# A change to a kernel

A Trainium2 kernel in raw Bass. Each change is traced through the code before it is run; then its result is given, and at the end why.

## The inputs

From the reference program:

~~~python
D_MODEL = 1024
BATCH = 1
SEQ = 1024
DEPTH = 1
MEM_LEN = 256
HEAD_DIM = 64
SWA_HEADS = 8
SWA_KV_HEADS = 2
WINDOW = 128
BLOCK = 128
N_BUCKETS = 32
MAX_DISTANCE = 128
GLA_HEADS = 4
GLA_DK = 32
GLA_DV = 64
GLA_RANK = 16
GLA_TAU = 16.0
GLA_CHUNK = 32
MEM_HEADS = 4
D_FF = 2816
EPS = 1e-6
SWA_Q_W = SWA_HEADS * HEAD_DIM
SWA_KV_W = SWA_KV_HEADS * HEAD_DIM
GLA_QK_W = GLA_HEADS * GLA_DK
GLA_V_W = GLA_HEADS * GLA_DV
MEM_Q_W = MEM_HEADS * HEAD_DIM
MIX_W = SWA_Q_W + GLA_V_W + MEM_Q_W
IN_SIZES = (SWA_Q_W, SWA_KV_W, SWA_KV_W, GLA_QK_W, GLA_QK_W, GLA_V_W, GLA_V_W, GLA_RANK, MEM_Q_W)
IN_W = SWA_Q_W + 2 * SWA_KV_W + 2 * GLA_QK_W + 2 * GLA_V_W + GLA_RANK + MEM_Q_W
kernel_name = "hymba_swa_sink_gla_memxattn_macaron"
_drawn_inputs = setup_inputs
def setup_inputs(seed: int = 0) -> dict:
    key = jax.random.key(seed)
    ks = jax.random.split(key, 24)
    L, D = DEPTH, D_MODEL
    return {
        "x": _normal(ks[0], (BATCH, SEQ, D), 1.0),
        "mem": _normal(ks[1], (BATCH, MEM_LEN, D), 1.0),
        "ffn1_norm": _gain(ks[2], (L, D)),
        "ffn1_w_gate": _normal(ks[3], (L, D, D_FF), D ** -0.5),
        "ffn1_w_up": _normal(ks[4], (L, D, D_FF), D ** -0.5),
        "ffn1_w_down": _normal(ks[5], (L, D_FF, D), D_FF ** -0.5),
        "mix_norm": _gain(ks[6], (L, D)),
        "mem_norm": _gain(ks[7], (L, D)),
        "w_in": _normal(ks[8], (L, D, IN_W), D ** -0.5),
        "w_mem_kv": _normal(ks[9], (L, D, 2 * MEM_Q_W), D ** -0.5),
        "swa_q_norm": _gain(ks[10], (L, HEAD_DIM)),
        "swa_k_norm": _gain(ks[11], (L, HEAD_DIM)),
        "swa_sinks": _normal(ks[12], (L, SWA_HEADS), 0.5),
        "rel_bias": _normal(ks[13], (N_BUCKETS, SWA_HEADS), 0.2),
        "gla_w_gate_up": _normal(ks[14], (L, GLA_RANK, GLA_QK_W), GLA_RANK ** -0.5),
        "gla_b_gate": _normal(ks[15], (L, GLA_QK_W), 0.01),
        "gla_out_norm": _gain(ks[16], (L, GLA_DV)),
        "mem_q_norm": _gain(ks[17], (L, HEAD_DIM)),
        "mem_k_norm": _gain(ks[18], (L, HEAD_DIM)),
        "w_out": _normal(ks[19], (L, MIX_W, D), MIX_W ** -0.5),
        "ffn2_norm": _gain(ks[20], (L, D)),
        "ffn2_w_gate": _normal(ks[21], (L, D, D_FF), D ** -0.5),
        "ffn2_w_up": _normal(ks[22], (L, D, D_FF), D ** -0.5),
        "ffn2_w_down": _normal(ks[23], (L, D_FF, D), D_FF ** -0.5),
    }
def setup_inputs(seed=0):
    import zlib
    import numpy as np
    out = dict(_drawn_inputs(seed))
    spreads = {}
    factors = {'mem_norm': 8.0,
     'swa_q_norm': 8.0,
     'swa_k_norm': 8.0,
     'swa_sinks': 64.0,
     'rel_bias': 13.095,
     'gla_b_gate': 43.909,
     'gla_out_norm': 11.306,
     'mem_q_norm': 8.0,
     'mem_k_norm': 8.0,
     'ffn2_norm': 3.103}
    for name, (base, spread) in spreads.items():
        noise = np.random.default_rng([zlib.crc32(name.encode()), seed]).standard_normal(out[name].shape)
        drawn = base * np.exp(spread * noise) if base else spread * noise
        out[name] = __import__('jax').numpy.asarray(drawn.astype(out[name].dtype))
    for name, factor in factors.items():
        out[name] = (out[name] * factor).astype(out[name].dtype)
    return out
~~~

## The kernel

This version passes the check below. Parts that the changes do not touch are left out, as marked.

~~~python
from contextlib import ExitStack
import itertools
import numpy as np
import concourse.bass as bass
from concourse import mybir
F32 = mybir.dt.float32
F32R = mybir.dt.float32r
U8 = mybir.dt.uint8
ALU = mybir.AluOpType
ACT = mybir.ActivationFunctionType
AX = mybir.AxisListType
P = 128
D = 1024
T = 1024
KT = D // P
HALF = 512
NHALF = T // HALF
# ... lines 18 to 20 left out
KB = 1024
EPS = 1e-6
MEM = 256
NB = T // P
HEAD = 64
# ... lines 26 to 32 left out
LEVELS = 8
SPLITS = LEVELS - 1
# ... lines 35 to 50 left out
def build(nc, x_in, mem_in, w_gate1, w_up1, w_down1, w_proj, w_mem, w_out, w_gate2, w_up2, w_down2, gains_in,
# ... lines 52 to 54 left out
    with ctx:
        sb = lambda name, shape, dt=F32: ctx.enter_context(nc.sbuf_tensor(name, shape, dt))
        sem = lambda name: ctx.enter_context(nc.semaphore(name))
# ... lines 58 to 60 left out
        ident = sb("ident", [P, P])
# ... lines 62 to 64 left out
        eps = sb("eps", [P, 1])
# ... lines 66 to 73 left out
        masks = sb("masks", [P, SPLITS, HEAD], U8)
        rstd_tok = sb("rstd_tok", [P, KT + 2])
        places = itertools.count()
        def place(at, *tensors):
            skip = [(f"skip{next(places)}", [P, at // 4], F32)] if at else []
            return phase(*skip, *tensors)[len(skip):]
        xT, hT_hi, hT_lo = place(0, ("xT", [P, KT, T], F32), ("hT_hi", [P, KT, T], F32R), ("hT_lo", [P, KT, T], F32R))
        qg, kg = zip(*[place((48 + 32 * i) * KB, (f"qg{i}", [P, SPLITS, P], F32), (f"kg{i}", [P, SPLITS, P], F32))
# ... lines 82 to 87 stand in the diff
        bias_dram = nc.dram_tensor("bias_dram", (SWA_HEADS * P * ROW,), F32, kind="Internal").ap()
        act_dram = nc.dram_tensor("act_dram", (len(PARTS) * PAIRS * P, HALF), F32, kind="Internal").ap()
        x_dram = nc.dram_tensor("x_dram", (D, T), F32, kind="Internal").ap()
        his, los, raws = ({}, {}), ({}, {}), ({}, {})
        for f, order in enumerate((PARTS, PARTS[4::-1] + PARTS[5:])):
            for c, r in enumerate(order):
                his[f][r], los[f][r] = place((32 + 16 * c) * KB, (f"hi{r}_{f}", [P, KK, HALF], F32R),
                                             (f"lo{r}_{f}", [P, KK, HALF], F32R))
                raws[f][r] = place((40 + 16 * c) * KB, (f"raw{r}_{f}", [P, KK, HALF], F32))[0]
            los[f]["B22"] = place(24 * KB, (f"loB22_head{f}", [P, KK, HALF], F32R))[0]
            his[f]["B12"], los[f]["B12"] = his[f][("T4", "T2")[f]], his[f]["T3"]
        raws[1]["T1"] = place(112 * KB, ("rawT1_first", [P, KK, HALF], F32))[0]
        ring8 = place(196 * KB, ("ring8", [P, 2, HALF], F32R))[0]
        ring, w_raw = place(144 * KB, ("ring", [P, RING, 2, HALF], F32R), ("w_raw", [P, 2, 4, HALF], F32))
        ring_raw = place(144 * KB, ("ring_raw", [P, RING, 2, HALF], F32))[0]
        down_raw = place(144 * KB, ("down_raw", [P, DOWN_RING, 2, HALF], F32))[0]
        down_ring = place(144 * KB, ("down_ring", [P, DOWN_RING, 2, HALF], F32R))[0]
        wd = [dict(zip(("11", "21", "22", "12"), place(32 * KB, *[(f"wd{q}", [P, PAIRS, HALF], F32)
                                                                  for q in ("11", "21", "22", "12")]))),
              dict(zip(("22", "21", "11"), place(46 * KB, *[(f"wd{q}_mirrored", [P, PAIRS, HALF], F32)
                                                            for q in ("22", "21", "11")])))]
        wd12_mirrored = (place(32 * KB, ("wd12_low", [P, 7, HALF], F32))[0],
                         place(112 * KB, ("wd12_high", [P, PAIRS - 7, HALF], F32))[0])
        G11, U11, act11 = place(188 * KB, ("G11", [P, HALF], F32), ("U11", [P, HALF], F32), ("act11", [P, HALF], F32))
        (G12, U12, G22, U22, G21, act22, act21, act12, actT1, actT2, actT3, actT4) = place(0, *[
            (n, [P, HALF], F32) for n in ("G12", "U12", "G22", "U22", "G21", "act22", "act21", "act12",
                                          "actT1", "actT2", "actT3", "actT4")])
        squares = {0: place(128 * KB, ("squares0", [P, KT, HALF], F32))[0],
                   1: place(80 * KB, ("squares1", [P, KT, HALF], F32))[0]}
        rel_bias, bucket_of = place(188 * KB, ("rel_bias", [N_BUCKETS + 1, SWA_HEADS], F32),
                                    ("bucket_of", [N_BUCKETS + 1, ROW], F32))
        bias_row = place(194 * KB, ("bias_row", [SWA_HEADS, ROW], F32))[0]
        masks_f, spans_raw = place(120 * KB, ("masks_f", [P, LEVELS, P], F32), ("spans_raw", [P, LEVELS, P], F32))
        memT, memT_hi, memT_lo = place(96 * KB, ("memT", [P, KT, MEM], F32), ("memT_hi", [P, KT, MEM], F32R),
                                       ("memT_lo", [P, KT, MEM], F32R))
        qT, mqT = place(96 * KB, ("qT", [P, 4, T], F32), ("mqT", [P, 2, T], F32))
        kT, mkT, mv, vg, gqk, log_a, ggT = place(
            144 * KB, ("kT", [P, T], F32), ("mkT", [P, 2, MEM], F32), ("mv", [P, 2, 2 * P], F32),
            ("vg", [P, NB, 3 * P], F32), ("gqk", [P, 2, T], F32), ("log_a", [P, NB, P], F32), ("ggT", [P, 2, T], F32))
        p_hi, p_lo = place(120 * KB, ("p_hi", [P, 3, D], F32R), ("p_lo", [P, 3, D], F32R))
        w_rank = place(176 * KB, ("w_rank", [P, KT, RANK_ROWS], F32))[0]
        p_raw = place(184 * KB, ("p_raw", [P, 3, D], F32))[0]
        (PT1, spans, Pg1, A_T0, A_T1, decays, edges, k_hat_tok, state, span_end, chunk_decay, row_max, shift, sink_shift,
         sink_exp, row_sum, row_inv) = place(
            120 * KB,
            ("PT1", [P, 2, HALF], F32), ("spans", [P, SPLITS + 1, P], F32), ("Pg1", [P, 4, 2 * P], F32),
            ("A_T0", [P, GLA_HEADS, P], F32), ("A_T1", [P, GLA_HEADS, P], F32),
            ("decays", [P, SPLITS + 2, P], F32), ("edges", [P, 2, 2, P], F32), ("k_hat_tok", [P, P], F32),
            ("state", [P, GLA_DV], F32), ("span_end", [P, NB], F32), ("chunk_decay", [P, NB], F32),
            ("row_max", [P, 8], F32), ("shift", [P, 12], F32), ("sink_shift", [P, 8], F32),
            ("sink_exp", [P, 8], F32), ("row_sum", [P, 12], F32), ("row_inv", [P, 12], F32))
        A_T = (A_T0, A_T1)
        square_hi = place(180 * KB, ("square_hi", [P, 2, HALF], F32R))[0]
        square_lo = place(196 * KB, ("square_lo", [P, 2, HALF], F32R))[0]
        bias, Pg0 = place(184 * KB, ("bias", [P, SWA_HEADS, 2 * P], F32), ("Pg0", [P, 4, 2 * P], F32))
        P_of = [Pg0[:], Pg1[:], rstd[:].rearrange("p (h k) -> p h k", h=4)]
        PT = (glu, PT1, glu)
        ps = ctx.enter_context(nc.psum_tensor("ps", [P, 8, HALF], F32))
# ... lines 146 to 158 left out
        (tok_summed, proj_ready, proj_taken, mem_hi_ready, mem_lo_ready, mem_split, mem_summed, mem_rooted, mem_normed, gate_ready,
         gate_biased, gate_min, gate_log, gate_summed, pool_product, diag_summed, diag_taken, head_squared, head_summed,
         head_rooted, head_normed, out_gate_tanh, out_gate_ready, out_added, gla_gated, gla_hi_ready, gla_lo_ready, state_cleared,
         head_inverted) = [sem(n) for n in (
            "tok_summed proj_ready proj_taken mem_hi_ready mem_lo_ready mem_split mem_summed mem_rooted mem_normed gate_ready "
# ... lines 164 to 166 left out
        scored, probs_ready, inverted, scaled, turned, pt_ready, values_done, shifted, sums_ready = [sem(n) for n in (
            "scored probs_ready inverted scaled turned pt_ready values_done shifted sums_ready").split()]
        (biased, swa_hi_ready, swa_lo_ready, mem_y_hi_ready, mem_y_lo_ready, spans_landed, span_summed, decay_ready, q_gated,
         k_gated, edge_ready, diag_set, level_ready, level_taken, k_hat_turned, k_hat_copied, kv_ready, state_ready,
         state_spread, o_ready, o_copied) = [sem(n) for n in (
            "biased swa_hi_ready swa_lo_ready mem_y_hi_ready mem_y_lo_ready spans_landed span_summed decay_ready q_gated "
# ... lines 173 to 205 left out
        def upper(t, l):
            s = P >> (l + 1)
            return t.rearrange("p (a u c) -> p a u c", u=2, c=s)[:, :, 1, :]
# ... lines 209 to 211 left out
        def wait(eng, s, value):
            if isinstance(value, int) and value <= 0:
                return
            eng.wait_ge(s, value)
# ... lines 216 to 253 left out
        def x_in_place(dve, f, h, m):
            if f == 0:
                dve.wait_ge(x_landed[4 * h + m // 2], 16)
            else:
                dve.wait_ge(out_added, out_count(2 * m + h))
                dve.wait_ge(proj_ready, NG + 1 if h == 0 and m < KK else NG + 2 * KT)
# ... lines 260 to 374 left out
        def head_gated(dve, f, h, a, at, out_):
# ... lines 376 to 381 left out
            nc.vector.tensor_tensor(out_[:], ps[:, pair_bank(h, a, 1), :], at[:], ALU.mult).then_inc(acted, 1)
# ... lines 383 to 510 left out
        def ffn_scalar(act, f):
# ... lines 512 to 545 left out
            def op(i, s, last):
                to = ahead(i, s, last)
# ... lines 548 to 595 left out
        def ffn_vector(dve, f):
# ... lines 597 to 602 left out
            def gated(i, out_, u, g, n_added, n_silu, name, n_t):
# ... lines 604 to 610 left out
                nc.vector.tensor_tensor(out_[:], u, g[:], ALU.mult).then_inc(acted, 1)
# ... lines 612 to 627 left out
            def op(i, s, last):
                to = ahead(i, s, last)
# ... lines 630 to 767 left out
        def down_add(dve, f, p, n, mh, h, bank, j):
# ... lines 769 to 779 left out
            nc.vector.scalar_tensor_tensor(out=dst, in0=ps[:, bank + j, :], scalar=0.5, in1=dst,
                                           op0=ALU.mult, op1=ALU.add).then_inc(down_added, 1)
# ... lines 782 to 816 left out
        def down_vector(dve, f):
# ... lines 818 to 820 left out
            for q in range(DOWN_STEPS):
                if f == 0 and q == 40:
                    dve.wait_ge(masks_landed, 16)
                    for l in range(SPLITS):
                        nc.vector.tensor_copy(masks[:, l, :].rearrange("p (a c) -> p a c", c=P >> (l + 1)),
                                              upper(masks_f[:, l, :], l)).then_inc(masks_ready, 1)
# ... lines 827 to 869 left out
        def down_sync(sp, f):
# ... lines 871 to 891 left out
            for k in range(17, 2 * DOWN_STEPS, 2):
# ... lines 893 to 899 left out
                if f == 0 and k in (91, 97, 103):
                    sp.wait_ge(masks_ready, SPLITS)
                    sp.wait_ge(bias_stored, 16)
                    unit_sync(sp, (k - 91) // 6)
        def spans_pool(pool):
# ... lines 905 to 910 left out
            pool.wait_ge(span_built, SPLITS)
            for l in range(SPLITS):
                c = P >> (l + 1)
                mid = lower(at, l)[:, :, c - 1:c].to_broadcast([P, HEAD // c, c])
                nc.gpsimd.tensor_tensor(upper(spans_raw[:, l, :], l), upper(at, l), mid, ALU.subtract).then_inc(span_built, 1)
                nc.gpsimd.tensor_tensor(lower(spans_raw[:, l, :], l), mid, lower(at, l), ALU.subtract).then_inc(span_built, 1)
            pool.wait_ge(span_built, 3 * SPLITS)
# ... lines 918 to 939 left out
        def norm_root(act, n, halves=range(NHALF)):
            for h in halves:
                bank = ps[:, BANK_NORM + h, :]
                act.wait_ge(norm_summed, NHALF * n + h + 1)
                nc.scalar.activation(bank, bank, ACT.Sqrt, bias=eps[:, 0:1], scale=1.0 / D).then_inc(norm_rooted, 1)
# ... lines 945 to 983 left out
        def norm_vector(dve, n, m, h):
            dve.wait_ge(h_hi_ready, split_count(n, m, h))
            dve.wait_ge(op_ready, Base(0).down_op + 2 * 6 * PAIRS)
            nc.vector.scalar_tensor_tensor(out=part(hT_lo, m, h), in0=part(xT, m, h), scalar=gains[:, n, m:m + 1],
                                           in1=part(hT_hi, m, h).bitcast(F32), op0=ALU.mult,
                                           op1=ALU.subtract).then_inc(h_ready, 1)
        def norm_pool(pool, n):
            started = set()
            for m, h in square_steps(n):
# ... lines 993 to 999 left out
                if h not in started:
                    started.add(h)
                    nc.gpsimd.tensor_scalar(acc, glu[:, c % 2, :], 1.0, 1.0, ALU.mult, ALU.mult).then_inc(sumsq_added, 1)
# ... lines 1003 to 1019 left out
        def unit_scalar(act, u):
            s = u % 3
            act.wait_ge(p_landed[s], 16 * (u // 3 + 1))
            if u < 3:
                act.wait_ge(masks_ready, SPLITS)
                act.wait_ge(spans_stored, 16)
            if u == NPROJ:
                act.wait_ge(span_summed, NB)
            if u == NPROJ + 1:
                act.wait_ge(turned, unit_count(1, NB - 1))
            if u == NPROJ + 2:
                act.wait_ge(values_done, unit_count(1, NB - 1))
            wait(act, proj_ready, unit_free(u))
# ... lines 1033 to 1038 stand in the diff
            nc.vector.tensor_tensor(w_rank[:], p_raw[:, s, :].rearrange("p (k c) -> p k c", c=P)[:, :, 0:RANK_ROWS],
                                    gains[:, 1, :].unsqueeze(2).to_broadcast([P, KT, RANK_ROWS]), ALU.mult
                                    ).then_inc(p_ready, 1)
        def unit_vector(dve, u, engine=None):
            s = u % 3
            dve.wait_ge(p_hi_ready, u + 1 - (u > RANK_UNIT))
# ... lines 1045 to 1052 left out
        for n in PROJ[3:]:
            if n == "mv0":
                groups += [("mv", 0), ("mv", 1)]
# ... lines 1056 to 1061 left out
        gi = {g: i for i, g in enumerate(groups)}
        NG = len(groups)
        def units_of(name):
            return {"v": [0, 1, 2], "mv": [6, 7]}.get(name) or [PROJ.index(name)]
# ... lines 1066 to 1073 left out
        for m in range(KT):
            last_group[NPROJ + m] = NG + max(out_count(2 * m), out_count(2 * m + 1))
        normed = [("mk0", 0), ("mk1", 0)] + [(n, h) for n in ("k", "q0", "q1", "q2", "q3", "mq0", "mq1")
                                             for h in range(NHALF)]
        def normed_at(i):
            n, h = normed[i]
            cols = slice(h * HALF, (h + 1) * HALF)
            if n[:2] == "mk":
                return mkT[:, int(n[2]), :], head_gains[:, 3:4]
            if n[:2] == "mq":
                return mqT[:, int(n[2]), cols], head_gains[:, 2:3]
# ... lines 1085 to 1087 left out
        def width(i):
            return MEM if normed[i][0][:2] == "mk" else HALF
# ... lines 1090 to 1117 left out
        def head_root(act, i, w):
            act.wait_ge(head_summed, i + 1)
            nc.scalar.activation(head_bank(i, w), head_bank(i, w), ACT.Sqrt, bias=eps[:, 0:1],
                                 scale=1.0 / HEAD).then_inc(head_rooted, 1)
        def head_norm(dve, i, at, gain, w):
# ... lines 1123 to 1126 left out
            nc.vector.scalar_tensor_tensor(out=at, in0=at, scalar=gain, in1=bank, op0=ALU.mult, op1=ALU.mult
                                           ).then_inc(head_normed, 1)
        DELAY = 2
        def proj_bank(i):
            return i % 4 if i < NG - 2 else 6 + i - (NG - 2)
# ... lines 1132 to 1147 left out
        def proj_tensor(pe):
            for i, (n, h) in enumerate(groups):
# ... lines 1150 to 1154 left out
                wait(pe, proj_taken, i - 3)
                if i == NG - 2:
                    pe.wait_ge(diag_taken, 1)
                if i == NG - 1:
                    spans_of(pe, 0)
                    pe.wait_ge(proj_taken, NG - 2)
# ... lines 1161 to 1163 left out
                if n in ("mv", "mk0", "mk1"):
# ... lines 1165 to 1167 left out
                for k in range(0 if n == "glr" else KT):
                    kc = slice(k * P, (k + 1) * P)
                    if n == "v":
                        pe.wait_ge(h_ready, split_count(1, k, h // 4))
                        tok = slice(h * P, (h + 1) * P)
                        mm = split_product(nc, ps[:, i % 4, 0:3 * P], hT_hi[:, k, tok], hT_lo[:, k, tok],
                                           p_hi[:, 0:3, kc], p_lo[:, 0:3, kc], k == 0, k == KT - 1)
                    elif n == "mv":
                        tok = slice(h * P, (h + 1) * P)
                        mm = split_product(nc, ps[:, i % 4, 0:2 * P], memT_hi[:, k, tok], memT_lo[:, k, tok],
                                           p_hi[:, 0:2, kc], p_lo[:, 0:2, kc], k == 0, k == KT - 1)
                    elif n in ("mk0", "mk1"):
                        s = us[0] % 3
                        mm = split_product(nc, ps[:, i % 4, 0:MEM], p_hi[:, s, kc], p_lo[:, s, kc],
                                           memT_hi[:, k, :], memT_lo[:, k, :], k == 0, k == KT - 1)
                    else:
                        s = us[0] % 3
# ... lines 1185 to 1190 stand in the diff
                    pe.wait_ge(down_added, Base(1).evict)
                    for t in range(NB):
                        mm = nc.tensor.matmul(ps[:, 5, t:t + 1], rstd[:, t * P:(t + 1) * P], ones[:, 0:1],
                                              start=True, stop=True)
                    mm.then_inc(tok_summed, 1)
                    norm_sum(pe, 1)
                if i == NB - 1:
# ... lines 1198 to 1202 left out
                    nc.tensor.matmul(ps[:, 4, 0:MEM], ones[:, :], memT[:, 0, :], start=True, stop=True
                                     ).then_inc(mem_summed, 1)
                small = delayed(i)
                if small and small[0] == "gate":
                    g = small[1]
                    pe.wait_ge(proj_taken, gi[("glr", g)] + 1)
# ... lines 1209 to 1218 left out
                if i == gi[("k", 1)]:
                    pe.wait_ge(gains_scaled, 4)
                    pe.wait_ge(pool_product, 1)
                    for t in range(NB):
                        mm = nc.tensor.matmul(ps[:, 6, t * GLA_HEADS:(t + 1) * GLA_HEADS], ggT[:, 0, blk(t)], head_of[:, :],
# ... lines 1224 to 1236 left out
        def mem_split_vector(dve):
            for k in range(KT):
                dve.wait_ge(mem_hi_ready, k + 1)
                nc.vector.scalar_tensor_tensor(out=memT_lo[:, k, :], in0=memT[:, k, :], scalar=mem_gain[:, k:k + 1],
                                               in1=memT_hi[:, k, :].bitcast(F32), op0=ALU.mult,
                                               op1=ALU.subtract).then_inc(mem_lo_ready, 1)
        def proj_scalar(act):
            mem_split_scalar(act)
            act.wait_ge(tok_summed, 1)
            nc.scalar.activation(ps[:, 5, 0:KT], ps[:, 5, 0:KT], ACT.Sqrt, bias=eps[:, 0:1],
# ... lines 1247 to 1251 left out
            for i, (n, h) in enumerate(groups):
                for u in prefetch.get(i, []):
                    unit_scalar(act, u)
                if i == NB - 1:
                    act.wait_ge(mem_summed, 1)
                    nc.scalar.activation(ps[:, 5, KT:KT + 2], ps[:, 5, KT:KT + 2], ACT.Sqrt, bias=eps[:, 0:1],
                                         scale=1.0 / D).then_inc(mem_rooted, 1)
                    nc.scalar.activation(ps[:, 4, 0:MEM], ps[:, 4, 0:MEM], ACT.Sqrt, bias=eps[:, 0:1],
                                         scale=1.0 / D).then_inc(mem_rooted, 1)
                small = delayed(i)
                if small and small[0] == "gate":
# ... lines 1263 to 1267 left out
                    nc.scalar.activation(bank, bank, ACT.Exp, scale=-1.0).then_inc(gate_log, 1)
# ... lines 1269 to 1272 left out
                if (n, h) in normed:
                    j = normed.index((n, h))
                    act.wait_ge(proj_taken, i + 1)
# ... lines 1276 to 1278 left out
        def proj_vector(dve):
            mem_split_vector(dve)
            dve.wait_ge(mem_rooted, 1)
            nc.vector.reciprocal(rstd_tok[:, 0:KT], ps[:, 5, 0:KT]).then_inc(mem_normed, 1)
            dve.wait_ge(mem_normed, 1)
            for i, (n, h) in enumerate(groups):
                if i == 3:
                    norm_recip(dve, 1)
                if i == NB:
                    dve.wait_ge(mem_rooted, 3)
                    nc.vector.reciprocal(rstd_tok[:, KT:KT + 2], ps[:, 5, KT:KT + 2]).then_inc(mem_normed, 1)
                    nc.vector.reciprocal(memT[:, 0, :], ps[:, 4, 0:MEM]).then_inc(mem_normed, 1)
                    dve.wait_ge(mem_normed, 3)
                for u in prefetch.get(i, []):
                    unit_vector(dve, u)
                if i == RANK_AT:
                    rank_weights(dve)
                if i == NG - 1:
# ... lines 1297 to 1304 stand in the diff
                if n == "v":
                    ins = nc.vector.tensor_scalar(vg[:, h, :], bank[:, 0:3 * P], rstd_tok[:, h:h + 1], None, ALU.mult)
                elif n == "mv":
                    ins = nc.vector.tensor_scalar(mv[:, h, :], bank[:, 0:2 * P], rstd_tok[:, KT + h:KT + h + 1], None,
                                                  ALU.mult)
                elif n in ("mk0", "mk1"):
                    ins = nc.vector.tensor_tensor(mkT[:, int(n[2]), :], bank[:, 0:MEM], memT[:, 0, :], ALU.mult)
                elif n == "gq":
                    ins = nc.vector.scalar_tensor_tensor(out=gqk[:, 0, cols], in0=bank, scalar=float(GLA_DK) ** -0.5,
                                                         in1=rstd[:, cols], op0=ALU.mult, op1=ALU.mult)
                elif n == "glr":
                    ins = nc.vector.tensor_tensor(glu[:, h, :], bank, rstd[:, cols], ALU.mult)
                else:
                    at = {"gk": lambda: gqk[:, 1, cols], "k": lambda: kT[:, cols],
                          "g": lambda: ggT[:, int(n[2]), cols], "m": lambda: mqT[:, int(n[2]), cols],
                          "q": lambda: qT[:, int(n[1]), cols]}
                    dst = at[n if n in at else n[0]]()
                    ins = nc.vector.tensor_tensor(dst, bank, rstd[:, cols], ALU.mult)
                ins.then_inc(proj_taken, 1)
                small = delayed(i)
                if small and small[0] == "gate":
# ... lines 1326 to 1329 left out
                    nc.vector.tensor_tensor(of, of, gate_bias[:].unsqueeze(1).to_broadcast([P, 4, P]), ALU.add
# ... lines 1331 to 1339 left out
                if i == gi[("q0", 0)]:
# ... lines 1341 to 1346 left out
        def blk(n):
            return slice(n * P, (n + 1) * P)
        def band(n):
            return slice(P, 2 * P) if n == 0 else slice(0, 2 * P)
        def key_tiles(n, u):
            return (1,) if n == 0 and u < 2 else (0, 1)
        SCORE_BANK = (0, 2, 0)
        TURN_BANK = (2, 4, 4)
        VALUE_BANK, O_BANK, LEVEL_BANK, SPAN_BANK = 6, 7, 4, 2
        def swa_head(c):
            return 4 * (c // 2 % 2) + 2 * (c // 4) + c % 2
        def unit_count(u, n):
            return 3 * n + u + 1
        def probs_count(u, n):
# ... lines 1361 to 1366 stand in the diff
            return LEVEL_BANK if (u, n) == (1, 0) else SCORE_BANK[u]
        def scores(pe, u, n):
            if u == 0:
                wait(pe, probs_ready, probs_count(2, n - 1))
            elif n:
                pe.wait_ge(decay_ready, 4 * n + 4)
            keys = slice(n * P - P + band(n).start, n * P + P)
            for jj in range(2):
                for g in range(2):
                    r = slice(g * HEAD, (g + 1) * HEAD)
                    at = slice(jj * 2 * P + band(n).start, (jj + 1) * 2 * P)
                    mm = nc.tensor.matmul(ps[:, score_bank(u, n) + g, at], qT[r, 2 * u + jj, blk(n)], kT[r, keys],
                                          start=True, stop=True)
            mm.then_inc(scored, 1)
        def spans_of(pe, n):
            wait(pe, pt_ready, unit_count(0, n - 1))
# ... lines 1383 to 1389 left out
        def bias_max(dve, u, n):
            dve.wait_ge(scored, unit_count(u, n))
            wait(dve, turned, unit_count(u, n - 1))
            for i in range(4):
                c = 4 * u + i
                s = ps[:, score_bank(u, n) + i // 2, (i % 2) * 2 * P + band(n).start:(i % 2 + 1) * 2 * P]
                nc.vector.tensor_tensor_reduce(out=P_of[u][:, i, band(n)], in0=s, in1=bias[:, swa_head(c), band(n)], scale=1.0,
                                               scalar=sinks[:, swa_head(c):swa_head(c) + 1], op0=ALU.add, op1=ALU.max,
                                               accum_out=row_max[:, c:c + 1]).then_inc(biased, 1)
            dve.wait_ge(biased, 8 * n + 4 * u + 4)
            hs = slice(4 * u, 4 * u + 4)
            nc.vector.tensor_scalar(shift[:, hs], row_max[:, hs], -1.0, None, ALU.mult).then_inc(shifted, 1)
            own = sinks[:].rearrange("p (g u j) -> p g u j", g=2, u=2)[:, :, u, :]
            two = lambda t: t[:, hs].rearrange("p (g j) -> p g j", g=2)
            nc.vector.tensor_tensor(two(sink_shift), own, two(row_max), ALU.subtract
                                    ).then_inc(shifted, 1)
        def gate_edges(dve, n):
            dve.wait_ge(decay_ready, 4 * n + 4)
            wait(dve, o_ready, n - 1)
            wait(dve, k_hat_turned, n - 1)
            nc.vector.tensor_tensor(edges[:, n % 2, :, :], decays[:, SPLITS:SPLITS + 2, :], gqk[:, :, blk(n)], ALU.mult
                                    ).then_inc(edge_ready, 1)
        def denominators(dve, u, n):
            hs = slice(4 * u, 4 * u + 4)
            dve.wait_ge(probs_ready, probs_count(u, n))
            nc.vector.tensor_tensor(row_sum[:, hs], row_sum[:, hs], sink_exp[:, hs], ALU.add).then_inc(sums_ready, 1)
# ... lines 1416 to 1430 stand in the diff
                wait(pe, pt_ready, unit_count(2, n - 1))
                wait(pe, swa_lo_ready, n)
                wait(pe, mem_y_lo_ready, n)
                wait(pe, o_copied, n)
                for l in range(SPLITS):
                    c = P >> (l + 1)
# ... lines 1437 to 1443 stand in the diff
                if u == 0:
                    pe.wait_ge(biased, 8 * n + 8)
                elif u == 1:
                    pe.wait_ge(level_taken, SPLITS * (n + 1))
                else:
                    pe.wait_ge(pt_ready, unit_count(1, n))
# ... lines 1450 to 1456 stand in the diff
                pe.wait_ge(level_taken, SPLITS * (n + 1))
                nc.tensor.transpose(ps[:, VALUE_BANK, 0:P], edges[:, n % 2, 1, :], ident[:, :]).then_inc(k_hat_turned, 1)
            def key_values(n):
                pe.wait_ge(k_hat_copied, n + 1)
                for h in range(GLA_HEADS):
                    r = slice(h * GLA_DK, (h + 1) * GLA_DK)
# ... lines 1463 to 1465 left out
            def gla_out(n):
                pe.wait_ge(level_taken, SPLITS * (n + 1))
# ... lines 1468 to 1476 left out
            def values(u, n):
                pe.wait_ge(pt_ready, unit_count(u, n))
# ... lines 1479 to 1481 left out
                for kt in tiles:
                    for g in range(2):
                        r = slice(g * HEAD, (g + 1) * HEAD)
                        mm = nc.tensor.matmul(ps[r, VALUE_BANK, u * 2 * P:(u + 1) * 2 * P], vg[:, n - 1 + kt, r],
                                              PT[u][:, kt, g * 2 * P:(g + 1) * 2 * P], start=kt == tiles[0], stop=kt == 1)
                mm.then_inc(values_done, 1)
            def mem_values(n):
                pe.wait_ge(pt_ready, unit_count(2, n))
                pe.wait_ge(o_copied, n + 1)
                for t in range(2):
                    for kt in range(2):
                        for a in range(2):
                            r = slice(a * HEAD, (a + 1) * HEAD)
                            at = 2 * P + t * P
                            mm = nc.tensor.matmul(ps[r, O_BANK, at:at + P], mv[:, kt, (2 * t + a) * HEAD:(2 * t + a + 1) * HEAD],
                                                  PT[2][:, kt, (2 * a + t) * P:(2 * a + t + 1) * P],
                                                  start=kt == 0, stop=kt == 1)
# ... lines 1499 to 1510 stand in the diff
                else:
                    pe.wait_ge(probs_ready, probs_count(2, n))
                    head_sum(pe, GLA_OUT, HALF)
                    head_sum(pe, GLA_OUT + 1, HALF)
                turn(1, n)
# ... lines 1516 to 1518 left out
                if more:
                    scores(pe, 1, n + 1)
                    key_values(n)
                    turn(2, n)
                    values(0, n)
                else:
                    values(0, n)
                    turn(2, n)
# ... lines 1527 to 1529 left out
        def mix_scalar(act):
            def gate_decays(n):
                act.wait_ge(span_summed, n + 1)
                wait(act, q_gated, n)
# ... lines 1534 to 1536 left out
                nc.scalar.activation(total, ps[:, SPAN_BANK + 1, HALF - 1:HALF], ACT.Copy, scale=1.0 / GLA_TAU
                                     ).then_inc(decay_ready, 1)
                nc.scalar.activation(decays[:, 0:SPLITS + 1, :],
                                     ps[:, SPAN_BANK:SPAN_BANK + 2, :].rearrange("p b (l t) -> p (b l) t", t=P), ACT.Exp,
                                     scale=1.0 / GLA_TAU).then_inc(decay_ready, 1)
                act.wait_ge(decay_ready, 4 * n + 1)
                nc.scalar.activation(chunk_decay[:, n:n + 1], total, ACT.Exp).then_inc(decay_ready, 1)
                nc.scalar.activation(decays[:, SPLITS + 1, :], ps[:, SPAN_BANK + 1, 3 * P:4 * P], ACT.Exp, bias=total,
                                     scale=-1.0 / GLA_TAU).then_inc(decay_ready, 1)
            def exps(u, n):
                act.wait_ge(shifted, 5 * n + 2 * u + 1)
                for i in range(4):
                    p, c = P_of[u][:, i, band(n)], 4 * u + i
                    nc.scalar.activation(p, p, ACT.Exp, bias=shift[:, c:c + 1], accum_out=row_sum[:, c:c + 1]
                                         ).then_inc(probs_ready, 1)
                act.wait_ge(shifted, 5 * n + 2 * u + 2)
                nc.scalar.activation(sink_exp[:, 4 * u:4 * u + 4], sink_shift[:, 4 * u:4 * u + 4], ACT.Exp
                                     ).then_inc(probs_ready, 1)
            def mem_exps(n):
                act.wait_ge(shifted, 5 * n + 5)
# ... lines 1557 to 1563 stand in the diff
                act.wait_ge(turned, unit_count(u, n))
                if u == 0:
                    wait(act, values_done, unit_count(2, n - 1))
                elif u == 1:
                    wait(act, values_done, unit_count(1, n - 1))
                else:
                    act.wait_ge(values_done, unit_count(0, n))
                tiles = key_tiles(n, u)
                at = slice(tiles[0], 2)
# ... lines 1573 to 1578 left out
            def o_copy(n):
                act.wait_ge(o_ready, n + 1)
                nc.scalar.activation(gqk[:, :, blk(n)], ps[:, O_BANK, 0:2 * P].rearrange("p (j t) -> p j t", j=2), ACT.Copy
                                     ).then_inc(o_copied, 1)
            def out_gate(n):
                wait(act, out_gate_ready, n)
                nc.scalar.activation(tanh_of[:], ggT[:, :, blk(n)], ACT.Tanh, scale=0.5).then_inc(out_gate_tanh, 1)
            def first_square(c):
                act.wait_ge(o_copied, NB // 2)
                act.wait_ge(scored, unit_count(1, NB // 2 - 1))
                head_square(act, GLA_OUT + c, gla_item(c)[2], HALF)
            def swa_hi(n):
                act.wait_ge(values_done, unit_count(1, n))
                nc.scalar.activation(hT_hi[:, 0:4, blk(n)], ps[:, VALUE_BANK, :].rearrange("p (j t) -> p j t", j=4), ACT.Copy
                                     ).then_inc(swa_hi_ready, 1)
            def mem_hi(n):
# ... lines 1595 to 1600 stand in the diff
                more = n + 1 < NB
                exps(1, n)
                mem_exps(n)
                pt_copy(0, n)
                if more:
                    gate_decays(n + 1)
# ... lines 1607 to 1615 left out
                    exps(0, n + 1)
                    out_gate(n)
                pt_copy(2, n)
                swa_hi(n)
                if n in FIRST_SQUARE_AT:
# ... lines 1621 to 1641 stand in the diff
                for l in range(SPLITS):
                    c = P >> (l + 1)
                    a = HEAD // c
                    to = A_T[n % 2][:].rearrange("p h (a u c) -> p h a u c", u=2, c=c)[:, :, :, 1, :]
                    mask = masks[:, l, :].rearrange("p (a c) -> p a c", c=c).unsqueeze(1).to_broadcast([P, GLA_HEADS, a, c])
                    got = ps[:, LEVEL_BANK:LEVEL_BANK + GLA_HEADS, l * HEAD:(l + 1) * HEAD].rearrange(
                        "p h (a c) -> p h a c", c=c)
                    if l:
                        dve.wait_ge(level_taken, SPLITS * n + l)
                    nc.vector.copy_predicated(to, mask, got).then_inc(level_taken, 1)
            def update_state(n):
# ... lines 1653 to 1656 left out
                dve.wait_ge(decay_ready, 4 * n + 3)
                nc.vector.scalar_tensor_tensor(out=state[:], in0=state[:], scalar=chunk_decay[:, n:n + 1],
                                               in1=ps[:, VALUE_BANK, P:P + GLA_DV], op0=ALU.mult, op1=ALU.add
                                               ).then_inc(state_ready, 1)
            def gate_out(n):
                dve.wait_ge(out_gate_tanh, n + 1)
                nc.vector.scalar_tensor_tensor(out=ggT[:, :, blk(n)], in0=tanh_of[:], scalar=1.0, in1=ggT[:, :, blk(n)],
                                               op0=ALU.add, op1=ALU.mult).then_inc(out_gate_ready, 1)
            def swa_lo(n):
                dve.wait_ge(swa_hi_ready, n + 1)
                nc.vector.tensor_tensor(hT_lo[:, 0:4, blk(n)], ps[:, VALUE_BANK, :].rearrange("p (j t) -> p j t", j=4),
                                        hT_hi[:, 0:4, blk(n)].bitcast(F32), ALU.subtract).then_inc(swa_lo_ready, 1)
            def mem_lo(n):
                dve.wait_ge(mem_y_hi_ready, n + 1)
# ... lines 1671 to 1678 stand in the diff
                    gate_edges(dve, n)
                if not more:
                    gate_out(n - 1)
                denominators(dve, 1, n)
                take_levels(n)
                if more:
                    bias_max(dve, 0, n + 1)
                mem_denominators(n)
                if more:
# ... lines 1688 to 1694 stand in the diff
                    gate_out(n)
                    gla_norm(dve, 0)
                swa_lo(n)
# ... lines 1698 to 1704 stand in the diff
                nc.gpsimd.tensor_tensor(A_T[n % 2][:], ident[:].unsqueeze(1).to_broadcast([P, GLA_HEADS, P]),
                                        diag_of[:, n, :].unsqueeze(2).to_broadcast([P, GLA_HEADS, P]), ALU.mult
                                        ).then_inc(diag_set, 1)
            def gate_k(n):
                pool.wait_ge(decay_ready, 4 * n + 2)
                wait(pool, level_ready, n - 1)
                nc.gpsimd.tensor_tensor(kg_of(n)[:], decays[:, 0:SPLITS, :],
                                        gqk[:, 1, blk(n)].unsqueeze(1).to_broadcast([P, SPLITS, P]), ALU.mult
                                        ).then_inc(k_gated, 1)
            def scale(u, n):
# ... lines 1715 to 1721 stand in the diff
                pool.wait_ge(state_ready, n + 1)
                pool.wait_ge(o_ready, n + 1)
                nc.gpsimd.tensor_tensor(state_heads[:], state[:].unsqueeze(1).to_broadcast([P, GLA_HEADS, GLA_DV]),
                                        head_of[:].unsqueeze(2).to_broadcast([P, GLA_HEADS, GLA_DV]), ALU.mult
                                        ).then_inc(state_spread, 1)
# ... lines 1727 to 1729 left out
            pool.wait_ge(proj_ready, NG)
# ... lines 1731 to 1743 left out
        def gla_item(c):
            j, h = c % 2, c // 2
            cols = slice(h * HALF, (h + 1) * HALF)
            return j, cols, gqk[:, j, cols]
# ... lines 1748 to 1751 left out
        def gla_norm(dve, c):
# ... lines 1753 to 1756 left out
            nc.vector.tensor_tensor(at, at, ggT[:, j, cols], ALU.mult).then_inc(gla_gated, 1)
# ... lines 1758 to 1764 left out
        def out_tensor(pe):
            def product(g, tiles):
                m, h = g // 2, g % 2
                s = (NPROJ + m) % 3
                cols = slice(h * HALF, (h + 1) * HALF)
                pe.wait_ge(p_ready, NPROJ + m + 1)
                for k in tiles:
# ... lines 1772 to 1777 left out
                    kc = slice(k * P, (k + 1) * P)
# ... lines 1779 to 1783 left out
            for g in range(4):
# ... lines 1785 to 1787 left out
                if g == 0:
                    pe.wait_ge(pt_ready, unit_count(2, NB - 1))
# ... lines 1790 to 1830 left out
        def out_vector(dve):
# ... lines 1832 to 1841 left out
            for i, g in enumerate(OUT_ORDER):
# ... lines 1843 to 1856 left out
                dve.wait_ge(proj_ready, NG + i + 1)
# ... lines 1858 to 1879 left out
        def _(sp):
# ... lines 1881 to 1901 left out
            sp.wait_ge(biased, 8 * NB)
            unit_sync(sp, NPROJ)
            sp.wait_ge(turned, unit_count(0, NB - 1))
# ... lines 1905 to 1924 left out
        def _(pool):
            nc.gpsimd.memset(eps[:], EPS).then_inc(const_set, 1)
# ... lines 1927 to 1930 left out
            pool.dma_start(bias_dram.rearrange("(h p u) -> h p u", h=SWA_HEADS, p=P),
                           bias_row[:].unsqueeze(1).to_broadcast([SWA_HEADS, P, ROW])).then_inc(bias_stored, 16)
# ... lines 1933 to 1936 left out
            pool.wait_ge(proj_taken, gi[("gq", 1)] + 1)
            nc.gpsimd.tensor_tensor(ggT[:, 0, :], gqk[:, 0, :], gqk[:, 1, :], ALU.mult).then_inc(pool_product, 1)
# ... lines 1939 to 1986 left out
        def _(dve):
# ... lines 1988 to 2017 left out
            for c, by in ((0, float(HEAD) ** -0.5), (2, float(HEAD) ** -0.5), (4, 0.5)):
                nc.vector.tensor_scalar(head_gains[:, c:c + 1], head_gains[:, c:c + 1], by, None,
                                        ALU.mult).then_inc(gains_scaled, 1)
# ... lines 2021 to 2078 left out
    at = {"q": 0, "k": 512, "v": 640, "gq": 768, "gk": 896, "gv": 1024, "gg": 1280, "glr": 1536, "mq": 1552}
# ... lines 2080 to 2122 left out
~~~

## The check

Each version is built for the chip and then run in the instruction-level simulator with its race detector on. The run must end, and the outputs must be finite and agree with the reference within bounds. A version can fail by a data race, a semaphore race, a deadlock, NaN or inf, wrong values, a read of memory that it has not written, or a refusal by the build. The simulator fills memory that was never written with NaN and refuses most reads of bytes that still belong to an earlier tile. The race detector takes semaphore waits and drains, with what follows from them, as order. Queue order serves between TensorE's matmuls and transposes, except in the row-tile case below; on another engine it does not order a compute instruction's write after an earlier compute instruction's read, whatever the distance. It also counts as data races, when nothing orders them, two engines on one PSUM bank and 32-partition quadrant, reads included; two matmuls from different row tiles of one tiling mode into one bank and quadrant; and two Pool instructions in which different Q7 cores both read or both write the same 16 partitions, the cores being counted from each operand's start partition. A wait on an engine's compute instruction covers its earlier compute instructions. Most reads of SBUF or PSUM bytes last written under another tensor's name are refused, padding included.

## Change 1, to the kernel above

~~~diff
--- before.py
+++ after.py
@@ -82,6 +82,8 @@
                        for i in range(2)])
         state_heads = place(55 * KB, ("state_heads", [P, GLA_HEADS, GLA_DV], F32))[0]
         tanh_of = place(87 * KB, ("tanh_of", [P, 2, P], F32))[0]
+        hi_raw, lo_raw = place(32 * KB, ("hi_raw", [P, KT, T], F32), ("lo_raw", [P, KT, T], F32))
+        qg_first, probs_first = hi_raw[:, 0:SPLITS, 2 * P:3 * P], lo_raw[:, 0:4, 2 * P:4 * P]
         kg_first = place(196 * KB, ("kg_first", [P, SPLITS, P], F32))[0]
         glu, rstd = place(196 * KB, ("glu", [P, NHALF, HALF], F32), ("rstd", [P, T], F32))
         spans_dram = nc.dram_tensor("spans_dram", (P, LEVELS, P), F32, kind="Internal").ap()
@@ -1033,6 +1035,7 @@
             nc.scalar.activation(p_hi[:, s, :], p_raw[:, s, :], ACT.Copy).then_inc(p_hi_ready, 1)
         RANK_UNIT = PROJ.index("glr")
         RANK_AT = 4
+        MEM_SCORES_AT = 2
         def rank_weights(dve):
             s = RANK_UNIT % 3
             dve.wait_ge(p_landed[s], 16 * (RANK_UNIT // 3 + 1))
@@ -1185,6 +1188,8 @@
                         cols = slice(h * HALF, (h + 1) * HALF)
                         mm = split_product(nc, ps[:, proj_bank(i), :], p_hi[:, s, kc], p_lo[:, s, kc],
                                            hT_hi[:, k, cols], hT_lo[:, k, cols], k == 0, k == KT - 1)
+                    if i == NG - 1 and k == MEM_SCORES_AT:
+                        mem_scores(pe, 0)
                 mm.then_inc(proj_ready, 1)
                 if i == 1:
                     pe.wait_ge(sumsq_added, sumsq_count(1))
@@ -1297,8 +1302,10 @@
                     dve.wait_ge(bias_landed, 16)
                     bias_max(dve, 0, 0)
                     bias_max(dve, 1, 0)
+                    denominators(dve, 0, 0)
                     gate_edges(dve, 0)
-                    denominators(dve, 0, 0)
+                    mem_max(dve, 0)
+                    gate_q(dve, 0)
                 dve.wait_ge(proj_ready, i + 1)
                 bank = ps[:, proj_bank(i), :]
                 cols = slice(h * HALF, (h + 1) * HALF)
@@ -1361,6 +1368,10 @@
             return 14 * n + min(5 * u + 5, 14)
         def scaled_count(u, n):
             return 12 * n + 4 * u + 4
+        def qg_of(n):
+            return qg[n % 2][:] if n else qg_first
+        def probs_of(u, n):
+            return probs_first if (u, n) == (2, 0) else P_of[u]
         def kg_of(n):
             return kg[n % 2] if n else kg_first
         def score_bank(u, n):
@@ -1416,15 +1427,26 @@
             dve.wait_ge(sums_ready, 2 * n + u + 1)
             wait(dve, scaled, scaled_count(u, n - 1))
             nc.vector.reciprocal(row_inv[:, hs], row_sum[:, hs]).then_inc(inverted, 1)
+        def mem_scores(pe, n):
+            wait(pe, biased, 8 * n + 4)
+            for t in range(2):
+                for a in range(2):
+                    r = slice(a * HEAD, (a + 1) * HEAD)
+                    mm = nc.tensor.matmul(ps[:, SCORE_BANK[2] + a, t * MEM:(t + 1) * MEM], mqT[r, t, blk(n)],
+                                          mkT[r, t, :], start=True, stop=True)
+            mm.then_inc(scored, 1)
+        def mem_max(dve, n):
+            dve.wait_ge(scored, unit_count(2, n))
+            wait(dve, probs_ready, probs_count(2, n - 1))
+            nc.vector.tensor_reduce(shift[:, 8:12], ps[:, SCORE_BANK[2]:SCORE_BANK[2] + 2, :].rearrange(
+                "p a (b k) -> p (a b) k", k=MEM), AX.X, ALU.max, negate=True).then_inc(shifted, 1)
+        def gate_q(dve, n):
+            dve.wait_ge(decay_ready, 4 * n + 2)
+            wait(dve, level_ready, n - 1)
+            nc.vector.tensor_tensor(qg_of(n), decays[:, 0:SPLITS, :],
+                                    gqk[:, 0, blk(n)].unsqueeze(1).to_broadcast([P, SPLITS, P]), ALU.mult
+                                    ).then_inc(q_gated, 1)
         def mix_tensor(pe):
-            def mem_scores(n):
-                wait(pe, biased, 8 * n + 4)
-                for t in range(2):
-                    for a in range(2):
-                        r = slice(a * HEAD, (a + 1) * HEAD)
-                        mm = nc.tensor.matmul(ps[:, SCORE_BANK[2] + a, t * MEM:(t + 1) * MEM], mqT[r, t, blk(n)],
-                                              mkT[r, t, :], start=True, stop=True)
-                mm.then_inc(scored, 1)
             def levels(n):
                 pe.wait_ge(q_gated, n + 1)
                 pe.wait_ge(k_gated, n + 1)
@@ -1437,7 +1459,7 @@
                     for h in range(GLA_HEADS):
                         r = slice(h * GLA_DK, (h + 1) * GLA_DK)
                         to = ps[:, LEVEL_BANK + h, l * HEAD:(l + 1) * HEAD].rearrange("p (a c) -> p a c", c=c)
-                        mm = nc.tensor.matmul(to, kg_of(n)[r, l, :], upper(qg[n % 2][r, l, :], l), start=True, stop=True)
+                        mm = nc.tensor.matmul(to, kg_of(n)[r, l, :], upper(qg_of(n)[r, l, :], l), start=True, stop=True)
                 mm.then_inc(level_ready, 1)
             def turn(u, n):
                 pe.wait_ge(scaled, scaled_count(u, n))
@@ -1450,7 +1472,7 @@
                 for kt in key_tiles(n, u):
                     for i in range(4):
                         tr = nc.tensor.transpose(ps[:, TURN_BANK[u] + kt, i * P:(i + 1) * P],
-                                                 P_of[u][:, i, kt * P:(kt + 1) * P], ident[:, :])
+                                                 probs_of(u, n)[:, i, kt * P:(kt + 1) * P], ident[:, :])
                 tr.then_inc(turned, 1)
             def turn_k_hat(n):
                 pe.wait_ge(edge_ready, n + 1)
@@ -1499,12 +1521,14 @@
                 mm.then_inc(values_done, 1)
             for n in range(NB):
                 more = n + 1 < NB
-                mem_scores(n)
                 if n == 0:
+                    turn(0, n)
                     pe.wait_ge(proj_taken, NG)
-                    pe.wait_ge(biased, 8)
-                levels(n)
-                turn(0, n)
+                    levels(n)
+                else:
+                    mem_scores(pe, n)
+                    levels(n)
+                    turn(0, n)
                 if more:
                     scores(pe, 0, n + 1)
                     spans_of(pe, n + 1)
@@ -1557,7 +1581,7 @@
                 wait(act, turned, unit_count(2, n - 1))
                 for i in range(4):
                     c = 8 + i
-                    nc.scalar.activation(P_of[2][:, i, :], ps[:, SCORE_BANK[2] + i // 2, (i % 2) * MEM:(i % 2 + 1) * MEM],
+                    nc.scalar.activation(probs_of(2, n)[:, i, :], ps[:, SCORE_BANK[2] + i // 2, (i % 2) * MEM:(i % 2 + 1) * MEM],
                                          ACT.Exp, bias=shift[:, c:c + 1], accum_out=row_sum[:, c:c + 1]
                                          ).then_inc(probs_ready, 1)
             def pt_copy(u, n):
@@ -1595,6 +1619,8 @@
                 act.wait_ge(values_done, unit_count(2, n))
                 nc.scalar.activation(hT_hi[:, 6:8, blk(n)], ps[:, O_BANK, 2 * P:4 * P].rearrange("p (j t) -> p j t", j=2),
                                      ACT.Copy).then_inc(mem_y_hi_ready, 1)
+            act.wait_ge(proj_taken, gi[("mv", 1)] + 1)
+            nc.scalar.activation(rstd_tok[:, 0:1], eps[:], ACT.Exp)
             gate_decays(0)
             exps(0, 0)
             for n in range(NB):
@@ -1621,21 +1647,10 @@
                     first_square(FIRST_SQUARE_AT.index(n))
                 mem_hi(n)
         def mix_vector(dve):
-            def mem_max(n):
-                dve.wait_ge(scored, unit_count(2, n))
-                wait(dve, probs_ready, probs_count(2, n - 1))
-                nc.vector.tensor_reduce(shift[:, 8:12], ps[:, SCORE_BANK[2]:SCORE_BANK[2] + 2, :].rearrange(
-                    "p a (b k) -> p (a b) k", k=MEM), AX.X, ALU.max, negate=True).then_inc(shifted, 1)
             def mem_denominators(n):
                 dve.wait_ge(probs_ready, probs_count(2, n))
                 wait(dve, scaled, scaled_count(2, n - 1))
                 nc.vector.reciprocal(row_inv[:, 8:12], row_sum[:, 8:12]).then_inc(inverted, 1)
-            def gate_q(n):
-                dve.wait_ge(decay_ready, 4 * n + 2)
-                wait(dve, level_ready, n - 1)
-                nc.vector.tensor_tensor(qg[n % 2][:], decays[:, 0:SPLITS, :],
-                                        gqk[:, 0, blk(n)].unsqueeze(1).to_broadcast([P, SPLITS, P]), ALU.mult
-                                        ).then_inc(q_gated, 1)
             def take_levels(n):
                 dve.wait_ge(level_ready, n + 1)
                 dve.wait_ge(diag_set, n + 1)
@@ -1671,8 +1686,6 @@
                 nc.vector.tensor_tensor(hT_lo[:, 6:8, blk(n)],
                                         ps[:, O_BANK, 2 * P:4 * P].rearrange("p (j t) -> p j t", j=2),
                                         hT_hi[:, 6:8, blk(n)].bitcast(F32), ALU.subtract).then_inc(mem_y_lo_ready, 1)
-            gate_q(0)
-            mem_max(0)
             for n in range(NB):
                 more = n + 1 < NB
                 if n:
@@ -1688,7 +1701,7 @@
                     if n:
                         gate_out(n - 1)
                     update_state(n)
-                    gate_q(n + 1)
+                    gate_q(dve, n + 1)
                     bias_max(dve, 1, n + 1)
                 else:
                     unit_vector(dve, NPROJ)
@@ -1698,7 +1711,7 @@
                 mem_lo(n)
                 if more:
                     denominators(dve, 0, n + 1)
-                    mem_max(n + 1)
+                    mem_max(dve, n + 1)
         def mix_pool(pool):
             def set_diagonal(n):
                 wait(pool, o_ready, n - 1)
@@ -1715,7 +1728,7 @@
                 pool.wait_ge(inverted, unit_count(u, n))
                 at = band(n) if u < 2 else slice(0, MEM)
                 for i in range(4):
-                    p = P_of[u][:, i, at]
+                    p = probs_of(u, n)[:, i, at]
                     nc.gpsimd.tensor_scalar(p, p, row_inv[:, 4 * u + i:4 * u + i + 1], 1.0, ALU.mult, ALU.mult
                                             ).then_inc(scaled, 1)
             def spread_state(n):
~~~

### Trace

1. Diff, in order.
   - New names `hi_raw` (32 KB to 64 KB) and `lo_raw` (64 KB to 96 KB), with views `qg_first` and `probs_first`.
   - Constant `MEM_SCORES_AT = 2`.
   - In `proj_tensor`, `mem_scores(pe, 0)` is issued inside group NG-1 after k = 2 (banks 0, 1; `biased`, `scored`).
   - In `proj_vector` at NG-1, `denominators(dve, 0, 0)` moves before `gate_edges`, and `mem_max` and `gate_q` are added.
   - Helpers `qg_of` and `probs_of`; `mem_scores`, `mem_max` and `gate_q` are hoisted.
   - `levels`, `turn`, `mem_exps` and `scale` use the helpers.
   - In `mix_tensor` at n = 0, `mem_scores` and the `biased` 8 wait go, and `turn(0, 0)` now precedes `levels(0)`.
   - `mix_scalar` gains a wait on `proj_taken` and an Exp into `rstd_tok[:, 0:1]`.
   - The leading `gate_q(0)` and `mem_max(0)` leave `mix_vector`.

2. Addresses of the new views. Row k of `hi_raw` starts at 32+4k KB, and `2 * P:3 * P` is bytes 1024 to 1536 of it. `qg_first` therefore takes 33, 37, 41, 45, 49, 53 and 57 KB, 512 bytes each. `hT_hi` has the same geometry at 32 KB, so these are its columns 256 to 383. `probs_first` takes 65-66, 69-70, 73-74 and 77-78 KB, the columns 256 to 511 of `hT_lo`. Row 4 falls in `qg[0]` (48 to 51.5 KB) and row 5 in `kg[0]` (51.5 to 55 KB), but `state_heads` (55 to 56 KB) is missed.

3. Is `qg[0]` written over `qg_first` too soon? Its first use is n = 2, where `wait(dve, level_ready, n - 1)` asks for 1. That is the end of `levels(0)`, the last reader. `kg_of(2)` has the same wait on Pool. Closed. `swa_hi(2)` writes columns 256 to 383 only after `values_done` of n = 2, later on TensorE than every n = 0 read.

4. Are projection reads of `hT_hi` and `hT_lo` finished when the new views are written? DVE at i = NG-1 has already waited `proj_ready` NG-1, so group NG-2 is complete. If the last group is an h = 1 group, it reads columns 512 to 1023 only. The group list is left out; the halves alternating in `normed` and the `gi[(name, 1)]` keys fit that. ACT writes `probs_first` after `shifted` 5, which follows `scored` 3 from TensorE, also past group NG-2.

5. `mem_scores(pe, 0)` at k = 2. `wait(pe, biased, 4)` needs `bias_max(0, 0)`, which needs `scored` 1. The call of `scores` for n = 0 is in left-out lines; the old DVE order already ran both `bias_max` calls before `proj_ready` NG. Banks 0 and 1 were read by `bias_max(0, 0)`, four increments, covered by the wait. The open group accumulates in `proj_bank(NG-1)` = 7, another bank, so its written-bits are untouched. Row half a goes to bank 0+a, so two row tiles never share a bank. `scored` becomes 3 = `unit_count(2, 0)`, in the old numbering.

6. DVE order at NG-1: `shifted` reaches 2, 4, then 5 by `mem_max`. `denominators(0, 0)` waits `probs_ready` 5, from `exps(0, 0)`, which needs only `shifted` 1 and 2 and `gate_decays(0)` before it. `gate_edges` waits `decay_ready` 4 and `gate_q` 2; ACT supplies both without anything from group NG-1's end. No cycle appears. `mem_exps(0)` avoids `rstd`, which DVE still reads for the last eviction.

7. Added Exp on ACT. It overwrites `rstd_tok[:, 0:1]`; the printed reader is the `v` eviction, before `mv`. The wait `proj_taken >= gi[("mv", 1)] + 1` covers these reads. The input `eps` is 1e-6, so the result is finite. Closed.

8. The removed `pe.wait_ge(biased, 8)` protected banks 4 and 5, where `scores(1, 0)` lies, from `levels(0)`. `levels` waits `q_gated` 1, and `gate_q(0)` follows `bias_max(1, 0)` on DVE. That wait covers the earlier reads, and bank 7 is covered by `proj_taken` NG.

9. `turn(0, 0)` is now first. `key_tiles(0, 0)` is `(1,)`, so it writes bank 3, where the span sums lie. Could `gate_decays(0)` still read bank 3? `scaled` 4 needs `inverted` 1, which needs `probs_ready` 5, later on ACT than `gate_decays(0)`. Ordered. `Pg0` is scaled in place before the transpose reads it. Closed.

10. What did the old order levels, then turn, also protect? `levels(0)` reads `kg_of(0)` = `kg_first`, placed at 196 KB: 7 × 128 × 4 = 3584 bytes, so 196 to 199.5 KB. `glu` also starts at 196 KB and takes 4 KB. `PT = (glu, PT1, glu)`, so `pt_copy(0, 0)` writes `glu`. With `at = slice(tiles[0], 2)` = `slice(1, 2)` it writes `glu[:, 1, :]`, bytes 198 to 200 KB. The overlap is 198 to 199.5 KB, which is `kg_first` for l = 4, 5 and 6.

11. Does anything hold `pt_copy(0, 0)` until `levels(0)` has read these bytes? Its printed waits are `act.wait_ge(turned, unit_count(0, 0))` = 1 and `wait(act, values_done, unit_count(2, -1))` = 0, which emits nothing. Formerly `turned` 1 came from a transpose behind `levels(0)` on TensorE, so it covered those reads. Now `turned` 1 is raised by `turn(0, 0)`, before `levels(0)` is issued.

12. Other ACT work before `pt_copy(0, 0)`: `exps(1, 0)` waits `shifted` 3 and 4, `mem_exps(0)` waits `shifted` 5 and `wait(act, turned, 0)`. None waits `level_ready` or anything DVE or Pool derives from it; `gate_q(0)` and `mem_max(0)` come before `levels(0)`. So ACT may write 198 to 199.5 KB while or before TensorE reads `kg_first`. The Trainium skill's architecture overview states that engines run in parallel and synchronise only through semaphores, and none lies between these two. The copy's body is left out, but no printed line there supplies the edge.

13. Later trips: for n ≥ 1, `kg_of(n)` is `kg[n % 2]` away from `glu`, and levels still precedes turn. For n = 7 nothing changes. The fault is confined to n = 0.

14. Weighing. The new buffers, bank reuse and counts close. The swap at n = 0 leaves the `kg_first` read of `levels(0)` and the `glu` write of `pt_copy(0, 0)` unordered on every schedule. If the copy lands first, the read would also meet bytes written under another name, but the missing order is certain. The forecast is a data race in SBUF between ACT and TensorE.

Verdict before the run: it fails with a data race (chance of passing: 14 in 100).

### Result

The version failed with a data race.

~~~text
RaceCondition: Single-core race (core 0)
READ(kg_first) without proper synchronization with prior op WRITE(glu) which is Activation instruction #599, but this READ is only synchronized with Activation instructions through #589.
Prior Instruction I-3123 : ACT Activation wait:S[turned]>=1 out=[dt.float32@glu_set+512:[[1024, 128], [1, 512]]] in=[dt.float32@ps_set+1536:[[4096, 128], [1, 512]], 0, 1, 0] func=ActivationFunctionType.Copy  update:S[pt_ready]++1
Current Instruction I-10507 :  PE Matmult out=[dt.float32@ps_set+2304:[[4096, 128], [1, 64]]] in=[dt.float32@hi_raw_set+4356:[[8192, 32], [8, 16], [1, 4]], dt.float32@kg_first_set+512:[[896, 32], [1, 128]]] start_tensor_calc=True stop_tensor_calc=True tile_size=(32, 128) tile_position=(0, 0) 
~~~

## Trying a fix

Steps 9 to 12 found this fault. The message's write at `glu_set+512` is `pt_copy(0, 0)` into `glu[:, 1, :]`, whose only wait shown is `turned` 1; its read at `kg_first_set+512` is `levels(0)` at l = 4. ACT needs a wait on `level_ready` there.

~~~diff
--- before.py
+++ after.py
@@ -1588,4 +1588,5 @@
                 act.wait_ge(turned, unit_count(u, n))
                 if u == 0:
+                    act.wait_ge(level_ready, n + 1)
                     wait(act, values_done, unit_count(2, n - 1))
                 elif u == 1:
~~~

The increment on the last matmul of `levels(0)` covers every read of `kg_first`, so the copy follows them, and `turn(0, 0)` stays first. For n ≥ 1 the levels already precede the turn, so the wait adds no edge. `levels(0)` needs `q_gated`, `k_gated` and `proj_taken` NG, none derived from this copy in the printed lines, so no cycle appears. A second fault in the new views or in left-out lines remains the main risk. Chance of passing: 84 in 100.

The patched version passed the check.

The run confirms that the added `level_ready` wait removes the race and that no second fault appears in the check; the patched version was not run on a chip. This cures the fault: the copy now follows the reads. For n ≥ 1 the wait is redundant. `turn(0, 0)` stays first, but the overlap of `pt_copy(0, 0)` with `levels(0)` is given up.

## Why change 1 failed

The rule is in the check: semaphore waits and drains are order, and a wait on an engine's compute instruction covers its earlier compute instructions, not later ones. Before the change, the copy's wait on `turned` reached back over `levels(0)`, because the transpose was issued behind it on TensorE.

A chip would be exposed too: the architecture page of the Trainium skill calls unsynchronised access to the same memory a real hazard. Probabilities could replace gated keys in the stationary operand.

The trace in hindsight. The forecast was right. Steps 10 and 11 decided it, and both hold: the 198 to 199.5 KB overlap, and the `turned` wait that no longer covers `levels(0)`.

Steps 4, 5 and 12 rested partly on left-out lines: the group list, the call of `scores` for n = 0, and the copy's body. The message settles the last, showing the copy's wait and its output. The patched version keeps the new `qg_first` and `probs_first` views, the early `mem_scores` and the swapped order, so the doubts weighed in steps 2 to 9 about these did not fail the check there.

To carry over. When a change swaps two steps on one engine, list every wait on the semaphore of the step that moved earlier. Check whether work behind such a wait writes bytes, under any name placed at that address, that the step now later reads or writes, reads bytes that it writes, or meets it in a PSUM bank and quadrant. If so, and the two are on different engines, semaphore waits or drains, with what follows from them, must order the two, unless one of them is moved to other bytes or to another bank or quadrant.
